# A change to a kernel

A Trainium2 kernel in Tile for eight cores. Each change is traced through the code before it is run; then its result is given, and at the end why.

## The reference

~~~python
import jax, jax.numpy as jnp
from jax import lax
import numpy as np
D_MODEL = 2048
BATCH = 1
SEQ = 256
DEPTH = 1
N_MIXERS = 2
N_A_LAYERS = (DEPTH + N_MIXERS - 1) // N_MIXERS
N_B_LAYERS = DEPTH // N_MIXERS
HGRN_EXPAND = 128
HGRN_HEADS = D_MODEL // HGRN_EXPAND
HGRN_KEY_DIM = HGRN_HEADS * HGRN_EXPAND
HGRN_HEAD_V = D_MODEL // HGRN_HEADS
CHUNK = 64
CONV_WIDTH = 3
FFN_DIM = 5632
EPS = 1e-6
kernel_name = "bidir_hgrn2_shortconv_convffn_hybrid"
def rmsnorm(x, w):
    x32 = x.astype(jnp.float32)
    y = x32 * lax.rsqrt(jnp.mean(x32 * x32, axis=-1, keepdims=True) + EPS)
    return (y * w.astype(jnp.float32)).astype(x.dtype)
def dwconv3(z, w):
    L = z.shape[1]
    zp = jnp.pad(z, ((0, 0), (1, 1), (0, 0)))
    return w[0] * zp[:, :L] + w[1] * zp[:, 1:L + 1] + w[2] * zp[:, 2:]
def chunked_gated_recurrence(q, k, log_f, v):
    N, H, L, K = q.shape
    V = v.shape[-1]
    n_chunks = L // CHUNK
    def to_chunks(t):
        return t.reshape(N, H, n_chunks, CHUNK, t.shape[-1]).transpose(2, 0, 1, 3, 4)
    causal_in_chunk = jnp.tril(jnp.ones((CHUNK, CHUNK), dtype=bool))[:, :, None]
    def step(S, inp):
        qi, ki, gi, vi = inp
        b = jnp.cumsum(gi, axis=2)
        inter = jnp.einsum('nhtk,nhkv->nhtv', qi * jnp.exp(b), S)
        diff = b[:, :, :, None, :] - b[:, :, None, :, :]
        decay = jnp.exp(jnp.where(causal_in_chunk, diff, -jnp.inf))
        scores = jnp.einsum('nhtk,nhsk,nhtsk->nhts', qi, ki, decay)
        intra = jnp.einsum('nhts,nhsv->nhtv', scores, vi)
        b_last = b[:, :, -1]
        k_dec = ki * jnp.exp(b_last[:, :, None, :] - b)
        S_new = jnp.exp(b_last)[..., None] * S + jnp.einsum('nhck,nhcv->nhkv', k_dec, vi)
        return S_new, inter + intra
    S0 = jnp.zeros((N, H, K, V), jnp.float32)
    _, o = lax.scan(step, S0, (to_chunks(q), to_chunks(k), to_chunks(log_f), to_chunks(v)))
    return o.transpose(1, 2, 0, 3, 4).reshape(N, H, L, V)
def hgrn2_mixer(h, w_in, w_out, g_norm_w, lb_fwd, lb_bwd):
    B_, L, _ = h.shape
    K, D = HGRN_KEY_DIM, D_MODEL
    u = h @ w_in
    q, f_f, f_b, v, g = jnp.split(u, [K, 2 * K, 3 * K, 3 * K + D], axis=-1)
    q = jax.nn.silu(q)
    def gates(f_raw, lb):
        f = lb + (1.0 - lb) * jax.nn.sigmoid(f_raw.astype(jnp.float32))
        return 1.0 - f, jnp.log(f)
    k_f, lf_f = gates(f_f, lb_fwd)
    k_b, lf_b = gates(f_b, lb_bwd)
    def heads(t, d):
        return t.reshape(t.shape[0], L, HGRN_HEADS, d).transpose(0, 2, 1, 3).astype(jnp.float32)
    rev = lambda t: t[:, ::-1]
    qs = heads(jnp.concatenate([q, rev(q)], axis=0), HGRN_EXPAND)
    ks = heads(jnp.concatenate([k_f, rev(k_b)], axis=0), HGRN_EXPAND)
    ls = heads(jnp.concatenate([lf_f, rev(lf_b)], axis=0), HGRN_EXPAND)
    vs = heads(jnp.concatenate([v, rev(v)], axis=0), HGRN_HEAD_V)
    o = chunked_gated_recurrence(qs, ks, ls, vs)
    o = o[:B_] + o[B_:, :, ::-1]
    o = o.transpose(0, 2, 1, 3)
    gh = g.reshape(B_, L, HGRN_HEADS, HGRN_HEAD_V)
    o = rmsnorm(o, g_norm_w) * jax.nn.silu(gh.astype(jnp.float32))
    return o.reshape(B_, L, D).astype(h.dtype) @ w_out
def short_conv_mixer(h, w_in, w_conv, w_out):
    u = h @ w_in
    gate_b, gate_c, x_in = jnp.split(u, 3, axis=-1)
    z = dwconv3(gate_c * x_in, w_conv)
    return (gate_b * z) @ w_out
def conv_ffn(h, w_in, w_conv, w_out):
    up = dwconv3(h @ w_in, w_conv)
    gate, val = jnp.split(up, 2, axis=-1)
    return (jax.nn.silu(gate) * val) @ w_out
def setup_float32(seed: int = 0) -> dict:
    key = jax.random.key(0)
    ks = jax.random.split(key, 16)
    D, K, F = D_MODEL, HGRN_KEY_DIM, FFN_DIM
    nrm = lambda k, shape, scale: jax.random.normal(k, shape, jnp.float32) * scale
    return {
        "x": nrm(ks[0], (BATCH, SEQ, D), 1.0),
        "hgrn_w_in": nrm(ks[1], (N_A_LAYERS, D, 3 * K + 2 * D), D ** -0.5),
        "hgrn_w_out": nrm(ks[2], (N_A_LAYERS, D, D), D ** -0.5),
        "hgrn_gnorm": 1.0 + nrm(ks[3], (N_A_LAYERS, HGRN_HEAD_V), 0.02),
        "hgrn_lower_bounds": nrm(ks[4], (2, N_A_LAYERS, K), 1.0),
        "sconv_w_in": nrm(ks[5], (N_B_LAYERS, D, 3 * D), D ** -0.5),
        "sconv_w_conv": nrm(ks[6], (N_B_LAYERS, CONV_WIDTH, D), CONV_WIDTH ** -0.5),
        "sconv_w_out": nrm(ks[7], (N_B_LAYERS, D, D), D ** -0.5),
        "ffn_w_in": nrm(ks[8], (DEPTH, D, 2 * F), D ** -0.5),
        "ffn_w_conv": nrm(ks[9], (DEPTH, CONV_WIDTH, 2 * F), CONV_WIDTH ** -0.5),
        "ffn_w_out": nrm(ks[10], (DEPTH, F, D), F ** -0.5),
        "norm_pre_mix": 1.0 + nrm(ks[11], (DEPTH, D), 0.02),
        "norm_post_mix": 1.0 + nrm(ks[12], (DEPTH, D), 0.02),
        "norm_pre_ffn": 1.0 + nrm(ks[13], (DEPTH, D), 0.02),
        "norm_post_ffn": 1.0 + nrm(ks[14], (DEPTH, D), 0.02),
    }
def reference_float32(x, hgrn_w_in, hgrn_w_out, hgrn_gnorm, hgrn_lower_bounds,
              sconv_w_in, sconv_w_conv, sconv_w_out,
              ffn_w_in, ffn_w_conv, ffn_w_out,
              norm_pre_mix, norm_post_mix, norm_pre_ffn, norm_post_ffn):
    lb = jnp.cumsum(jax.nn.softmax(hgrn_lower_bounds.astype(jnp.float32), axis=1), axis=1)
    lb = lb - lb[:, :1]
    for i in range(DEPTH):
        j = i // N_MIXERS
        h = rmsnorm(x, norm_pre_mix[i])
        if i % N_MIXERS == 0:
            m = hgrn2_mixer(h, hgrn_w_in[j], hgrn_w_out[j], hgrn_gnorm[j], lb[0, j], lb[1, j])
        else:
            m = short_conv_mixer(h, sconv_w_in[j], sconv_w_conv[j], sconv_w_out[j])
        x = x + rmsnorm(m, norm_post_mix[i])
        h = rmsnorm(x, norm_pre_ffn[i])
        x = x + rmsnorm(conv_ffn(h, ffn_w_in[i], ffn_w_conv[i], ffn_w_out[i]), norm_post_ffn[i])
    return x
_drawn_inputs = setup_float32
def setup_float32(seed=0):
    import zlib
    import numpy as np
    out = dict(_drawn_inputs(seed))
    spreads = {}
    factors = {'hgrn_gnorm': 3.392, 'norm_post_mix': 3.532, 'norm_pre_ffn': 3.352, 'norm_post_ffn': 4.829}
    for name, (base, spread) in spreads.items():
        noise = np.random.default_rng([zlib.crc32(name.encode()), seed]).standard_normal(out[name].shape)
        drawn = base * np.exp(spread * noise) if base else spread * noise
        out[name] = __import__('jax').numpy.asarray(drawn.astype(out[name].dtype))
    for name, factor in factors.items():
        out[name] = (out[name] * factor).astype(out[name].dtype)
    return out
def setup_inputs():
    return {k: jnp.asarray(v).astype(jnp.bfloat16) for k, v in setup_float32(0).items()}
def reference(**inputs):
    out = reference_float32(**{k: v.astype(jnp.float32) for k, v in inputs.items()})
    return jax.tree.map(lambda v: v.astype(jnp.bfloat16), out)
~~~

## The kernel

This version passes the check below. Parts that the changes do not touch are left out, as marked.

~~~python
import contextlib
import dataclasses
import ml_dtypes
import numpy as np
import concourse.bass as bass
import concourse.tile as tile
from concourse import mybir
BF = mybir.dt.bfloat16
F32 = mybir.dt.float32
AF = mybir.ActivationFunctionType
ALU = mybir.AluOpType
AX = mybir.AxisListType
GROUPS = [list(range(8))]
D = 2048
SEQ = 256
FFN = 5632
FL = FFN // 8
EPS = 1e-6
BIG = 1e19
HALVES = ((0, 129), (129, 127))
NJ = (65, 127)
JS = (2, 1)
LEVELS = ((0, 0), (1, 1), (2, 2), (3, 3), (5, 4), (6, 5), (7, 6))
NWARM = 7
HOLDS = ((), (17,), (21,), (19,))
def input_shard_spec():
    cores = ("core_a", "core_b", "hbm")
    return {
        "hgrn_w_out": (None, None, cores),
        "ffn_w_out": (None, None, cores),
        "norm_post_mix": (None, cores),
        "norm_post_ffn": (None, cores),
    }
# ... lines 34 to 36 left out
    def fill(slot, h, parity):
        for col in range(128):
            blk = col // h
            lo, hi = blk * h, blk * h + h
            odd = (blk % 2) if parity is None else parity
            out[(t >= lo) & (t <= col) if odd else (t > col) & (t < hi), slot, col] = 1.0
# ... lines 43 to 65 left out
def _parity_table():
    p = np.zeros((8, 128, 2), np.float32)
    for r in range(8):
        p[r, :, 0] = r % 2
        p[r, :, 1] = 1 - r % 2
    return p
def kernel(tc: tile.TileContext, ins: dict, outs: list) -> None:
# ... lines 73 to 84 left out
    mult, add = ALU.mult, ALU.add
    sync_edge = mybir.DependencyInfo(mybir.DependencyClass.Sync, mybir.DependencyReason.DATA)
    with (
        tc.tile_pool(name="const", bufs=1) as cst,
        tc.tile_pool(name="keep", bufs=1) as kp,
        tc.psum_pool(name="banks", bufs=1) as pp,
    ):
        turns = {}
        def bank(b, shape, dt, name):
            if not isinstance(b, int):
                turns[b] = turns.get(b, -1) + 1
                b = b[turns[b] % len(b)]
            return pp.tile(shape, dt, name=name, tag=f"bank{b}")
        ET = mybir.EngineType
        TR, DB, ZB, XB = (6, 7), (4, 5, 1), (3, 0, 4, 5, 1, 2), (6, 7, 4, 3, 5)
        ident = cst.tile([128, 128], BF, name="ident")
        rowsA = cst.tile([16, 128], BF, name="rowsA")
        rowsN = cst.tile([16, 128], BF, name="rowsN")
        rowsB = cst.tile([5, 128], BF, name="rowsB")
        rowsC = cst.tile([6, FL], BF, name="rowsC")
        segt = cst.tile([128, 2, 9, 128], BF, name="segt")
        mskt = cst.tile([128, 5 * 32 + 256], BF, name="mskt")
        nwb = cst.tile([128, 256], BF, name="nwb")
        par = cst.tile([128, 2], F32, name="par")
        epst = cst.tile([128, 1], F32, name="epst")
        dmask = cst.tile([128, 128], F32, name="dmask")
        mean1 = cst.tile([128, 1], BF, name="mean1")
        mean2 = cst.tile([128, 1], BF, name="mean2")
        onesb = cst.tile([128, 128], BF, name="onesb")
        onesf = cst.tile([128, 128], F32, name="onesf")
        zero = cst.tile([128, 512], BF, name="zero")
        colsA = cst.tile([128, 16], F32, name="colsA")
        colsN = cst.tile([128, 16], F32, name="colsN")
        colsB = cst.tile([128, 5], F32, name="colsB")
        w12 = cst.tile([128, 2], F32, name="w12")
        cols2 = cst.tile([128, 7, 6], F32, name="cols2")
        colsm = cst.tile([128, 3], F32, name="colsm")
        xT = kp.tile([128, 16, SEQ], BF, name="xT")
        xoT = kp.tile([128, 2, SEQ], BF, name="xoT")
        wO1 = kp.tile([128, 16, 256], BF, name="wO1")
        wFA = kp.tile([128, 16, 2, 384], BF, name="wFA")
        wFB = kp.tile([128, 16, 2, 320], BF, name="wFB")
        wFm = kp.tile([128, 16, 2, 64], BF, name="wFm")
        wG = kp.tile([128, 8, 5, 256], BF, name="wG")
        wG2 = kp.tile([128, 4, 256], BF, name="wG2")
        malls = [kp.tile([128, 2, 8, (T + 1) // 2 * 2], BF, name=f"mall{hf}") for hf, (_, T) in enumerate(HALVES)]
        stalls = [kp.tile([128, 8, 8], F32, name=f"stall{hf}") for hf in range(2)]
        stalla = kp.tile([128, 8, 2], F32, name="stalla")
        msta = kp.tile([128, 2], F32, name="msta")
        msts = [kp.tile([128, 2, 4], F32, name=f"mst{hf}") for hf in range(2)]
        mms = [kp.tile([128, 2, (T + 1) // 2 * 2], BF, name=f"mm{hf}") for hf, (_, T) in enumerate(HALVES)]
        sps = [kp.tile([128, 2, 4, T], BF, name=f"sp{hf}") for hf, (_, T) in enumerate(HALVES)]
        YS = (((0, 130), (128, 128)), ((0, 66), (66, 64), (128, 128)))
        yall = [[kp.tile([128, 8, n], BF, name=f"yall{hd}{i}") for i, (_, n) in enumerate(YS[hd])] for hd in range(2)]
        def rsqrt(dst, src, scale=1.0):
            return nc.scalar.activation(dst, src, AF.Abs_reciprocal_sqrt, scale=scale, bias=epst[0 : src.shape[0], :])
        def table(name):
            tc.keep_in_program_order(nc.scalar.preload_act_table_set(name))
        RSQRT = "abs_reciprocal_sqrt_and_small"
        xv = x2d.rearrange("(g p) d -> p g d", p=128)
        wv = w_in.rearrange("(c p) (s n) -> p c s n", p=128, s=5)
        def stat_mm(pst, hf, ct, ks, first):
            t0, T = HALVES[hf]
            nj = NJ[hf]
            for j in range(JS[hf]):
                lo = 0 if j == 0 else T - nj
                for k in ks:
                    nc.tensor.matmul(pst[0:nj, j, k : k + 1], sps[hf][:, ct, k, lo : lo + nj], (mean2 if k == 1 else mean1)[:], start=first and j == 0 and k == ks[0], stop=ct == 1, skip_group_check=True)
        def ffw(c, j):
            if j < 10:
                w, k = (wFA, j % 5) if j % 5 < 3 else (wFB, j % 5 - 3)
                return w[:, c, j // 5, k * 128 : k * 128 + 128]
            return wFm[:, c].rearrange("p s n -> p (s n)")
        def pair(jj):
            return (jj, jj + 5) if jj < 5 else (10,)
        T0 = HALVES[0][1]
        PARTS = ((0, 66), (66, T0 - 66))
        TA = T0
        pbs, bs = [], [kp.tile([128, TA], F32, name="b0")]
        def input_term(k, cs):
            for c in cs:
                if c == 0:
                    pbs.append(bank(4, [128, 136], F32, f"pb{k}"))
                nc.tensor.matmul(pbs[k][:, 0:TA], ffw(c, pair(k)[1]), xT[:, c, 0:TA], start=c == 0, stop=c == 15, skip_group_check=True)
        with tc.tile_pool(name="stage1", bufs=1) as s1:
            E = [[s1.tile([128, 3, n, 256], BF, name=f"E{i}{p}") for p, n in enumerate((4, 5))] for i in range(2)]
            wA = s1.tile([128, 16, 2, 256], BF, name="wA")
            wB = s1.tile([128, 16, 256], BF, name="wB")
            wC = s1.tile([128, 16, 2, 256], BF, name="wC")
            wCf = wC[:].rearrange("p c s n -> p (c s n)").rearrange("p (a g n) -> p a g n", a=2, g=2)
            xr = [wCf[:, 0, g, :] for g in range(2)]
            def load_x(eng, lo, n):
                eng.dma_start(wCf[:, 0, :, lo * 256 : (lo + n) * 256], xv[:, :, lo * 256 : (lo + n) * 256])
            def load_w(dst, s, i):
                nc.sync.dma_start(dst, wv[:, 4 * i : 4 * i + 4, s, bass.ds(pid * 256, 256)])
# ... lines 180 to 198 left out
            def hold(i, ins):
                tc.add_manual_dep(wfd[i].ins, ins.ins.name, sync_edge, reason="exchange first")
# ... lines 201 to 216 left out
            def pick(ap, h, odd):
                return ap.rearrange("p d (b two h) -> p d b two h", two=2, h=h)[:, :, :, odd, :]
# ... lines 219 to 228 left out
            xw0 = s1.tile([128, 16, SEQ], BF, name="xw0")
            ssqh = cst.tile([128, 2, 2], F32, name="ssqh")
            ssq0 = cst.tile([128, 2], F32, name="ssq0")
            r0 = cst.tile([128, 2], F32, name="r0")
            nr0 = cst.tile([128, 2], F32, name="nr0")
            wAf = wA[:].rearrange("p c s n -> p (c s n)")
            wBf = wB[:].rearrange("p c n -> p (c n)")
            L = wAf[:, 0:1024].rearrange("p (g n) -> p g n", g=2)
# ... lines 237 to 240 left out
            S = [s1.tile([128, 3, 256], BF, name=f"S{i}") for i in range(2)]
            dgr = s1.tile([128, 2, 128], BF, name="dgr")
            r0b = s1.tile([128, 256], F32, name="r0b")
            kd = s1.tile([128, 2, 256], BF, name="kd")
            AT = wBf[:, 1024:2048].rearrange("p (a b c) -> p a b c", a=2, b=2)
            spread = [s1.tile([128, 2, 4, 32], BF, name=f"spread{i}") for i in range(2)]
            comp = s1.tile([128, 2, 2, 32], BF, name="comp")
            sq = [s1.tile([128, 256], BF, name=f"sq{i}") for i in range(2)]
            rs = [scr[:, 2048 + 256 * i : 2304 + 256 * i] for i in range(2)]
            yt = [scr[:, 256 * i : 256 * i + 256] for i in range(2)]
            ysb = [s1.tile([128, SEQ], BF, name=f"ysb{i}") for i in range(2)]
            with tc.tile_pool(name="tmp", bufs=2) as tp:
# ... lines 253 to 256 left out
                def gates(cs):
                    for c in cs:
                        for g in range(2):
                            nc.tensor.matmul(pf[g][:], xw0[:, c, g * 128 : g * 128 + 128], wA[:, c].rearrange("p s n -> p (s n)"), start=c == 0, stop=c == 15)
                region = contextlib.ExitStack()
                region.enter_context(tc.manual_schedule(engines={ET.PE, ET.Activation, ET.DVE}))
                if True:
                    pts = []
                    def turn(k):
                        pt = bank(XB, [128, 2, 256], BF, "pt")
                        pts.append(pt)
                        for cc in range(2):
                            for g in range(2):
                                c = 2 * k + cc
                                nc.tensor.transpose(pt[:, cc, g * 128 : g * 128 + 128], xr[g][:, c * 128 : c * 128 + 128], ident[:])
                    def scaled_x(dst, cols, k):
                        for cc in range(2):
                            c = 2 * k + cc
                            nc.vector.tensor_scalar(dst[:, c, :], pts[k][:, cc, :], cols[:, c : c + 1], None, mult)
                    def columns(dst, rows, n):
                        p = bank(0, [128, 16], BF, "pr")
                        nc.tensor.transpose(p[:, 0:n], rows[:], ident[0:n, 0:n])
                        nc.vector.tensor_copy(dst[:], p[:, 0:n])
# ... lines 280 to 326 left out
                for i in range(16, len(wfd)):
                    tc.add_manual_dep(wfd[i].ins, wfd[i - (4 if i < 23 else 6 if i < 32 else 3)].ins.name, sync_edge, reason="short queue")
                es = {}
                def proj(dst, w, lo, hi):
                    for i in range(lo, hi):
                        c, hd = i // 2, i % 2
                        nc.tensor.matmul(dst[:, hd, :], w(c)[:, hd * 128 : hd * 128 + 128], xw0[:, c, :], start=i == 0, stop=c == 15, skip_group_check=True)
# ... lines 334 to 347 left out
                def scaled_v():
                    for hd, g, pv in vs_ready:
                        nc.scalar.mul(vs[:, g, hd * 128 : hd * 128 + 128], pv[:, g, :], r0[:, g : g + 1])
                    vs_ready.clear()
                left = [128]
                def fill(n, it=[]):
                    n = max(0, min(n, left[0]))
                    left[0] -= n
                    if not it:
                        it.append(work())
                    while n > 0:
                        n -= next(it[0])
                def scaled(i, ps):
                    zz, e = (scr[:, k : k + 512].rearrange("p (h n) -> p h n", h=2) for k in (512 * i, 2048 + 512 * i))
                    nc.vector.tensor_mul(zz, ps[:], r0b[:].unsqueeze(1).to_broadcast([128, 2, 256]))
                    return zz, e
                def silu_q():
                    zz, e = es["q"] = scaled(0, pq)
                    nc.scalar.activation(e, zz, AF.Exp, scale=-1.0)
                    nc.vector.tensor_scalar(e, e, BIG, 1.0, ALU.min, add)
                def Ev(hd, slot):
                    return E[hd][slot > 3][:, :, slot - 4 * (slot > 3), :]
                def decay(hd, i):
                    part, d, g = i // 4, i // 2 % 2, i % 2
                    lo, n = (4 + g, 4) if part else (1, 3)
                    pd = bank(DB, [128, 4, 128], F32, "pd")
                    nc.tensor.matmul(pd[:, 0:n], L[:, g, d * 256 + hd * 128 : d * 256 + hd * 128 + 128], segt[:, d, lo : lo + n, :], start=True, stop=True)
                    nc.scalar.activation(E[hd][part][:, 2 - 2 * d, lo - 4 * part : lo - 4 * part + n, g * 128 : g * 128 + 128], pd[:, 0:n], AF.Exp, scale=-1.0)
                def keys(hd):
                    pk = bank(TR, [128, 2, 256], BF, "pk")
                    for d in range(2):
                        for g in range(2):
                            nc.tensor.transpose(pk[:, 1 - d, g * 128 : g * 128 + 128], kr[:, g, d * 256 + hd * 128 : d * 256 + hd * 128 + 128], ident[:])
                    nc.vector.tensor_copy(S[hd][:, 0:3:2, :], pk[:])
                    nc.gpsimd.tensor_add(kd[:, hd, :], S[hd][:, 0, :], S[hd][:, 2, :])
                def queries(hd):
                    zz, e = es["q"]
                    nc.vector.tensor_mul(S[hd][:, 1, :], zz[:, hd], e[:, hd])
                def nearest(hd):
                    row = [128, 2, 256]
                    qb = S[hd][:, 1:2, :].to_broadcast(row)
                    v = Ev(hd, 0)
                    for odd in range(2):
                        nc.gpsimd.tensor_copy(pick(v[:, 1:2, :], 1, odd), pick(S[hd][:, 2 - 2 * odd : 3 - 2 * odd, :], 1, odd))
                    nc.vector.tensor_mul(v[:, 0:3:2, :], S[hd][:, 0:3:2, :], qb)
                    nc.vector.tensor_sub(v[:, 0:3:2, :], qb, v[:, 0:3:2, :])
                def fold(hd, part):
                    for slot, lvl in LEVELS[1:4] if part == 0 else LEVELS[4:]:
                        h = 1 << lvl
                        eng = nc.gpsimd if slot in (6, 7) else nc.vector
                        for odd in range(2):
                            o = slice(odd, odd + 2) if h < 32 else slice(0, 3, 2)
                            eng.tensor_mul(pick(Ev(hd, slot)[:, o, :], h, odd), pick(Ev(hd, slot)[:, 0:3:2, :], h, odd), pick(S[hd][:, 1 - odd : 3 - odd, :], h, odd))
                    if part:
                        for slot, odd in ((4, 0), (8, 1)):
                            c = odd * 128
                            nc.vector.tensor_mul(Ev(hd, slot)[:, 0:3:2, c : c + 128], Ev(hd, slot)[:, 0:3:2, c : c + 128], S[hd][:, 1 - odd : 3 - odd, c : c + 128])
# ... lines 405 to 417 left out
                def near_sum(hd, pc):
                    prod = tp.tile([128, 2, 5, 32], BF, name="prod", tag="prod")
                    nc.vector.tensor_mul(prod[:], pc[:], mskt[:, 0:160].rearrange("p (l t) -> p l t", t=32).unsqueeze(1).to_broadcast([128, 2, 5, 32]))
                    with nc.allow_low_precision("masked terms, one per row"):
                        nc.vector.tensor_reduce(comp[:, hd], prod[:].rearrange("p g l t -> p g t l"), AX.X, add)
                    nc.vector.tensor_mul(spread[hd][:], comp[:, hd].unsqueeze(2).to_broadcast([128, 2, 4, 32]), mskt[:, 288:416].rearrange("p (j t) -> p j t", j=4).unsqueeze(1).to_broadcast([128, 2, 4, 32]))
# ... lines 424 to 438 left out
                def far_copy(hd, pa):
                    nc.scalar.copy(AT[:, hd].rearrange("p a b -> p (a b)")[:, 128:384], pa[:].rearrange("p a b -> p (a b)")[:, 128:384])
                def far_sum(hd, pa):
                    paf = pa[:].rearrange("p a b -> p (a b)")
                    af = AT[:, hd].rearrange("p a b -> p (a b)")
                    ad = af.rearrange("p (a b) -> p a b", b=128)[:, 0:4:3, :]
                    pd_ = paf.rearrange("p (a b) -> p a b", b=128)[:, 0:4:3, :]
                    nc.vector.tensor_mul(ad, pd_, mskt[:, 160:288].unsqueeze(1).to_broadcast([128, 2, 128]))
                    nc.vector.tensor_add(ad, ad, spread[hd][:].rearrange("p g j t -> p g (j t)"))
                def heads_out(hd, sg, cs=slice(0, 256)):
                    nc.tensor.matmul(po[hd][:, cs], vs[:, sg, hd * 128 : hd * 128 + 128], AT[:, hd, sg, cs], start=sg == 0, stop=sg == 1, skip_group_check=True)
                def head_square(hd, cs=slice(0, 256)):
                    nc.scalar.activation(sq[hd][:, cs], po[hd][:, cs], AF.Square, scale=128**-0.5)
                def head_gate(hd, cs=slice(0, 256)):
                    nc.vector.scalar_tensor_tensor(yt[hd][:, cs], po[hd][:, cs], colsB[:, 4:5], Gt[:, hd, cs], mult, mult)
                def head_mean(hd, pn, cs=slice(0, 256)):
                    nc.tensor.matmul(pn[:, cs], onesb[:], sq[hd][:, cs], start=True, stop=True)
                def send_y(hd, i):
                    lo, n = YS[hd][i]
                    ya = yall[hd][i][:]
                    last = i == len(YS[hd]) - 1
                    y0 = 130 if last else lo
                    yi = nc.vector.tensor_mul(ysb[hd][:, y0 : lo + n], yt[hd][:, y0 : lo + n], rs[hd][:, y0 : lo + n])
                    for k in HOLDS[hd] if last else ():
                        hold(k, yi)
                    with tc.collective(replica_groups=GROUPS, shared_outs=[ya], sems=1, stream=f"y{hd}{i}") as cc:
                        inc = cc.remote_dma_broadcast_einops(ya, ysb[hd][:, lo : lo + n], remote_sem=cc.sems[0], repeat="R p t -> S p R t")
                        cc.wait_inc(cc.sems[0], inc, acquire=[ya])
                YC = (slice(0, 130), slice(130, 256))
                with region:
# ... lines 469 to 484 left out
                    for g in range(2):
                        nc.scalar.activation(uv[g], uv[g], AF.Exp, scale=-1.0)
                        if g == 0:
                            nc.scalar.copy(r0b[:], prb[:])
                        nc.vector.scalar_tensor_tensor(kr[:, g, :], ev[g], BIG, uv[g], ALU.min, mult)
                    wq = lambda c: wB[:, c, :]
                    pg = bank(0, [128, 2, 256], F32, "pg")
# ... lines 492 to 515 left out
                    for i in range(8):
                        fill(6 if i < 4 else 4)
                        decay(1, i)
                        if i == 3:
                            nearest(1)
                            fold(1, 0)
                    for hf, (t0, T) in enumerate(HALVES):
                        nc.gpsimd.tensor_mul(sps[hf][:, :, 3, :], xoT[:, :, t0 : t0 + T], xoT[:, :, t0 : t0 + T])
                    fill(64 - 128 + left[0])
# ... lines 525 to 564 left out
                    input_term(0, range(7, 16))
                    for i, cs in enumerate(YC):
                        pn = bank(TR, [128, 256], F32, "pn")
                        head_mean(1, pn, cs)
                        rsqrt(rs[1][:, cs], pn[:, cs])
                    pr2 = bank(0, [128, 7, 8], BF, "pr2")
                    for j in range(7):
                        lo = j * 128 if j < 6 else 576
                        n = min(128, FL - lo)
                        nc.tensor.transpose(pr2[0:n, j, 0:6], rowsC[:, lo : lo + n], ident[0:6, 0:6])
                    for k in range(3):
                        send_y(1, k)
                    nc.scalar.copy(bs[0][:], pbs[0][:, 0:TA])
                    nc.vector.tensor_copy(cols2[:, 0:5, :], pr2[:, 0:5, 0:6])
                    nc.vector.tensor_copy(colsm[0:64, :], pr2[0:64, 5, 0:6:2])
                    nc.vector.tensor_copy(colsm[64:128, :], pr2[64:128, 6, 1:6:2])
        with (
            tc.tile_pool(name="stage2", bufs=1) as s2,
            tc.tile_pool(name="tmp2", bufs=2) as tp,
        ):
            x1o = s2.tile([128, 2, SEQ], BF, name="x1o")
            z = s2.tile([128, 11, SEQ + 2], BF, name="z")
            acts, aalls = [], []
            for hf, (t0, T) in enumerate(HALVES):
                acts.append(s2.tile([128, 6, 128], BF, name=f"act{hf}"))
                aalls.append(s2.tile([128, 8, 6, 128], BF, name=f"aall{hf}"))
            if True:
                mws = [s2.tile([128, 2, T], BF, name=f"mw{hf}") for hf, (_, T) in enumerate(HALVES)]
                pms = [[bank(((1, 2), (3, 0))[hf][ct], [128, 136], F32, f"pm{hf}") for ct in range(2)] for hf in range(2)]
                def mview(hf):
                    return malls[hf][:, :, :, 0 : HALVES[hf][1]].rearrange("p h r t -> p r h t")
                def warm(n):
                    pw = bank(TR, [128, 512], F32, "pw")
                    for i in range(n):
                        nc.tensor.matmul(pw[:], zero[:, 0:128], zero[:], start=True, stop=True)
                def wout(head, hf, ct, rs=range(8), part=None):
                    t0, T = HALVES[hf]
                    ya, lo, a, n = yall[head][-1 if hf else 0], hf, 0, T
                    if part is not None:
                        ya, (a, n) = yall[1][part], PARTS[part]
                    for r in rs:
                        nc.tensor.matmul(pms[hf][ct][:, a : a + n], wO1[:, 2 * r + head, ct * 128 : ct * 128 + 128], ya[:, r, lo : lo + n], start=head + r == 0, stop=head == 1 and r == 7, skip_group_check=True)
                firsts, ahead = [], []
                def payload(hf, ct):
                    T = HALVES[hf][1]
                    msg = mms[hf][:, ct, 0:T]
                    if ct == 0:
                        firsts.append(nc.vector.tensor_scalar(msg, pms[hf][ct][:, 0:T], w12[:, ct : ct + 1], None, mult))
                    else:
                        late = nc.scalar.mul(msg, pms[hf][ct][:, 0:T], w12[:, ct : ct + 1])
                        tc.add_manual_dep(late.ins, (firsts[hf] if hf else ahead[0]).ins.name, sync_edge, reason="message order")
                def send_m(hf, ct, n):
                    mm, mall = mms[hf][:, ct : ct + n], malls[hf][:, ct : ct + n]
                    with tc.collective(replica_groups=GROUPS, shared_outs=[mall], sems=1, stream=f"m{hf}{ct}") as cc:
                        inc = cc.remote_dma_broadcast_einops(mall, mm, remote_sem=cc.sems[0], repeat="R p c t -> S p c R t")
                        cc.wait_inc(cc.sems[0], inc, acquire=[mall])
                def square(hf, ct):
                    pm = pms[hf][ct][:, 0 : HALVES[hf][1]]
                    nc.scalar.activation(sps[hf][:, ct, 0, :], pm, AF.Square)
                def weigh(hf, ct):
                    pm, wp = pms[hf][ct][:, 0 : HALVES[hf][1]], colsB[:, ct : ct + 1]
                    if ct == 0:
                        return nc.vector.tensor_scalar(mws[hf][:, ct, :], pm, wp, None, mult)
                    else:
                        nc.scalar.mul(mws[hf][:, ct, :], pm, wp)
                def cross(hf, ct):
                    t0, T = HALVES[hf]
                    sp, mw = sps[hf], mws[hf]
                    nc.vector.tensor_mul(sp[:, ct, 2, :], mw[:, ct, :], mw[:, ct, :])
                    nc.vector.tensor_mul(sp[:, ct, 1, :], mw[:, ct, :], xoT[:, ct, t0 : t0 + T])
                psts = {}
                def stats(hf, ks=range(4)):
                    psts[hf] = bank(TR, [128, 2, 4], F32, "pst")
                    for ct in range(2):
                        stat_mm(psts[hf], hf, ct, ks, ct == 0)
                def share(hf, early=False):
                    nj = NJ[hf]
                    mst, pst, stall = msts[hf], psts[hf], stalls[hf]
# ... lines 643 to 659 left out
                for hf, (t0, T) in enumerate(HALVES):
                    J, nj = JS[hf], NJ[hf]
                    st_.append(s2.tile([nj, J, 4], F32, name=f"st{hf}"))
                    rr_.append(s2.tile([nj, 2, J], F32, name=f"rr{hf}"))
                    dg1_.append(s2.tile([nj, J, nj], BF, name=f"dg1{hf}"))
                    dg2_.append(s2.tile([nj, J, nj], BF, name=f"dg2{hf}"))
                    r1b_.append(s2.tile([128, T], BF, name=f"r1b{hf}"))
                    r2s.append(s2.tile([128, T], F32, name=f"r2{hf}"))
                    h2s.append(s2.tile([128, 16, T], BF, name=f"h2{hf}"))
                def full_sum(hf):
                    nj = NJ[hf]
                    k0 = 1 - hf
                    return nc.vector.tensor_reduce(st_[hf][0:nj, :, k0:], stalls[hf][0:nj].rearrange("p r (j k) -> p j k r", j=2)[:, 0 : JS[hf], k0:], AX.X, add)
                def norm_a(hf):
                    t0, T = HALVES[hf]
                    nj = NJ[hf]
                    st, rr, dg1 = st_[hf], rr_[hf], dg1_[hf]
                    if hf == 0:
                        nc.vector.tensor_reduce(st[0:nj, :, 0], stalla[0:nj].rearrange("p r j -> p j r"), AX.X, add)
                    else:
                        full_sum(hf)
                    diag(dg1, hf, st[:, :, 0])
                    if hf:
                        rsqrt(rr[0:nj, 0, :], st[0:nj, :, 0])
                def diag(dg, hf, v):
                    nj = NJ[hf]
                    for j in range(JS[hf]):
                        nc.scalar.activation(dg[0:nj, j, 0:nj], dmask[0:nj, 0:nj], AF.Abs_reciprocal_sqrt, bias=v[0:nj, j : j + 1])
                def spread_out(hf, dg, ones):
                    t0, T = HALVES[hf]
                    nj = NJ[hf]
                    pb = bank(TR, [128, T], F32, "pb")
                    for j in range(JS[hf]):
                        lo = 0 if j == 0 else T - nj
                        nc.tensor.matmul(pb[:, lo : lo + nj], ones[0:nj, :], dg[0:nj, j, 0:nj], start=True, stop=True, skip_group_check=True)
                    return pb
                def norm_a2(hf):
                    pb = spread_out(hf, dg1_[hf], onesb)
                    if hf == 0:
                        first_piece(pb)
                    nc.scalar.copy(r1b_[hf][:], pb[:])
                def first_piece(pb):
                    for c in range(2):
                        nc.vector.tensor_mul(h2s[0][:, c, :], mview(0)[:, 0, c, :], pb[:])
                    for c in range(2):
                        nc.vector.tensor_add(h2s[0][:, c, :], h2s[0][:, c, :], xT[:, c, 0:T0])
                def norm_b(hf):
                    nj = NJ[hf]
                    st, rr = st_[hf], rr_[hf]
                    q1, q2 = rr[0:nj, 0, :], rr[0:nj, 1, :]
                    if hf == 0:
                        rsqrt(q1, st[0:nj, :, 0])
                        full_sum(0)
                    nc.gpsimd.tensor_mul(q2, st[0:nj, :, 2], q1)
                    nc.gpsimd.tensor_add(q2, q2, st[0:nj, :, 1])
                    nc.gpsimd.tensor_mul(q2, q2, q1)
                    nc.gpsimd.tensor_add(q2, q2, st[0:nj, :, 3])
                    diag(dg2_[hf], hf, rr[:, 1, :])
                def piece(hf, r, n, rb=None):
                    t0, T = HALVES[hf]
                    hv = h2s[hf][:, 2 * r : 2 * r + 2 * n, :]
                    nc.vector.tensor_mul(hv.rearrange("p (r h) t -> p r h t", h=2), mview(hf)[:, r : r + n], (rb or r1b_[hf])[:].unsqueeze(1).unsqueeze(1).to_broadcast([128, n, 2, T]))
                    nc.vector.tensor_add(hv, hv, xT[:, 2 * r : 2 * r + 2 * n, t0 : t0 + T])
                def resid(hf):
                    t0, T = HALVES[hf]
                    nc.gpsimd.tensor_mul(x1o[:, :, t0 : t0 + T], mws[hf][:], r1b_[hf][:].unsqueeze(1).to_broadcast([128, 2, T]))
                    nc.gpsimd.tensor_add(x1o[:, :, t0 : t0 + T], x1o[:, :, t0 : t0 + T], xoT[:, :, t0 : t0 + T])
                def norm_c(hf):
                    t0, T = HALVES[hf]
                    nj = NJ[hf]
                    pb = spread_out(hf, dg2_[hf], onesb)
                    nc.scalar.copy(r2s[hf][:], pb[:])
                def mixed(i):
                    nc.scalar.copy(wFm[:, 4 * i : 4 * i + 4], wFB[:, 4 * i : 4 * i + 4, :, 256:320])
                def tap(j, t):
                    return cols2[:, j % 5, 2 * t + j // 5 : 2 * t + j // 5 + 1] if j < 10 else colsm[:, t : t + 1]
                def glue(hf, jj):
# ... lines 737 to 739 left out
                    cv = [tp.tile([128, 2, 128], BF, name=f"cv{t}", tag=f"cv{t}", bufs=3) for t in range(3)]
                    for i, j in enumerate(js):
                        for t in range(2):
                            nc.scalar.mul(cv[t][:, i, :], z[:, j, a0 + t : a0 + t + 128], tap(j, t))
                        nc.vector.tensor_scalar(cv[2][:, i, :], z[:, j, a0 + 2 : a0 + 130], tap(j, 2), None, mult)
                    nc.vector.tensor_add(cv[0][:, 0:n], cv[0][:, 0:n], cv[1][:, 0:n])
                    nc.vector.tensor_add(cv[0][:, 0:n], cv[0][:, 0:n], cv[2][:, 0:n])
                    s = tp.tile([128, 128], BF, name="sg", tag="sg", bufs=3)
# ... lines 748 to 750 left out
                    else:
                        nc.scalar.activation(s[64:128, :], cv[0][0:64, 0, :], AF.Silu)
                        for i in range(2):
                            nc.vector.scalar_tensor_tensor(a[64 * i : 64 * i + 64, 5, :], s[64:128, :], par[64:128, 1 - i : 2 - i], cv[0][64:128, 0, :], mult, mult)
                def send(hf, j0, j1):
                    a, al = acts[hf], aalls[hf]
                    with tc.collective(replica_groups=GROUPS, shared_outs=[al[:, :, j0:j1, :]], sems=1, stream=f"a{hf}{j0}") as cc:
                        inc = cc.remote_dma_broadcast_einops(al[:, :, j0:j1, :], a[:, j0:j1, :], remote_sem=cc.sems[0], repeat="R p j t -> S p R j t")
                        cc.wait_inc(cc.sems[0], inc, acquire=[al[:, :, j0:j1, :]])
                def scale_rows(hf, jj, pz):
                    t0, T = HALVES[hf]
                    js = pair(jj)
                    n = len(js)
                    nc.vector.tensor_mul(z[:, js[0] : js[-1] + 1 : 5, 1 + t0 : 1 + t0 + T], pz[:, 0:n, 0:T], r2s[hf][:].unsqueeze(1).to_broadcast([128, n, T]))
                def up(hf, jj):
                    T = HALVES[hf][1]
                    pz = bank(ZB, [128, 2, 136], F32, "pz")
                    for i, j in enumerate(pair(jj)):
                        for c in range(16):
                            nc.tensor.matmul(pz[:, i, 0:T], ffw(c, j), h2s[hf][:, c, :], start=c + i == 0, stop=c == 15, skip_group_check=True)
                    scale_rows(hf, jj, pz)
                    glue(hf, jj)
                order = contextlib.ExitStack()
                order.enter_context(tc.manual_schedule(engines={ET.PE}))
                with tc.manual_schedule(engines={ET.Activation, ET.DVE}):
# ... lines 776 to 789 left out
                    stats(0, range(1))
                    share(0, True)
                    weigh(0, 1)
                    payload(0, 1)
# ... lines 794 to 808 left out
                    def mixer_term(ct, rs):
                        for r in rs:
                            nc.tensor.matmul(pa[:, 1, 0:TA], ffw(2 * r + ct, pair(0)[1]), mview(0)[:, r, ct, 0:TA], start=ct + r == 0, stop=ct == 1 and r == 7, skip_group_check=True)
                    mixer_term(0, range(8))
                    stats(0, range(1, 4))
# ... lines 814 to 819 left out
                    def part(cs):
                        for c in cs:
                            nc.tensor.matmul(pa[:, 0, 0:T0], ffw(c, pair(0)[0]), h2s[0][:, c, :], start=False, stop=c == 15, skip_group_check=True)
                            for k in range(2):
                                for i, j in enumerate(pair(1 + k)):
                                    nc.tensor.matmul(pz[k][:, i, 0:T0], ffw(c, j), h2s[0][:, c, :], start=c + i == 0, stop=c == 15, skip_group_check=True)
                    piece(0, 1, 1)
                    part(range(0, 2))
# ... lines 828 to 846 left out
                    za = s2.tile([128, TA], F32, name="za")
# ... lines 848 to 857 left out
                with order:
# ... lines 859 to 868 left out
                    a5s = [s2.tile([128, 4, 128], BF, name=f"a5{hf}") for hf in range(2)]
                    def merge(hf):
                        nc.vector.tensor_add(a5s[hf][:], aalls[hf][:, 0:8:2, 5, :], aalls[hf][:, 1:8:2, 5, :])
                    for jj in range(3):
                        up(1, jj)
                    x1r = s2.tile([128, 2, 256], BF, name="x1r")
                    x1all = s2.tile([128, 8, 2, 256], BF, name="x1all")
                    for g in range(2):
                        px = bank(TR, [128, 2, 128], BF, "px")
                        for ct in range(2):
                            nc.tensor.transpose(px[:, ct, :], x1o[:, ct, g * 128 : g * 128 + 128], ident[:])
                        nc.vector.tensor_copy(x1r[:, g, :], px[:].rearrange("p a b -> p (a b)"))
                    with tc.collective(replica_groups=GROUPS, shared_outs=[x1all[:]], sems=1, stream="x1") as cc:
                        inc = cc.remote_dma_broadcast_einops(x1all[:], x1r[:], remote_sem=cc.sems[0], repeat="R p g t -> S p R g t")
                        cc.wait_inc(cc.sems[0], inc, acquire=[x1all[:]])
                    send(1, 0, 3)
                    merge(0)
# ... lines 886 to 889 left out
                fins = [s2.tile([128, 2, 8, 65], F32, name=f"fin{hf}") for hf in range(2)]
                fms = s2.tile([128, 1], F32, name="fms")
                fss = s2.tile([128, 8, 1], F32, name="fss")
                bias = [s2.tile([128, 1], F32, name=f"bias{hf}") for hf in range(2)]
                r3s = [s2.tile([128, 1], F32, name=f"r3{hf}") for hf in range(2)]
                ov = out[0].rearrange("(g p) (r n) -> p g r n", p=128, r=8)
                def down(hf, cs, pf2, js):
                    al = aalls[hf]
                    for j in js:
                        for r in range(8 if j < 5 else 4):
                            if j < 5:
                                nc.tensor.matmul(pf2[:], al[:, r, j, :], wG[:, r, j, cs], start=j + r == 0, stop=False)
                            else:
                                nc.tensor.matmul(pf2[:], a5s[hf][:, r, :], wG2[:, r, cs], start=False, stop=r == 3)
                def ship(buf, msg, name, pat):
                    with tc.collective(replica_groups=GROUPS, shared_outs=[buf], sems=1, stream=name) as cc:
                        inc = cc.remote_dma_broadcast_einops(buf, msg, remote_sem=cc.sems[0], repeat=pat)
                        cc.wait_inc(cc.sems[0], inc, acquire=[buf])
                def power(hf, cs, pf2):
# ... lines 909 to 912 left out
                    msg = s2.tile([128, 1 + w], F32, name=f"msg{hf}{cs.start}")
                    fin = fins[hf][:, n]
                    jk = tp.tile([128, 128], BF, name="jk", tag="jk")
# ... lines 916 to 918 left out
                    if last:
                        tc.add_manual_dep(sqi.ins, sent[-1].ins.name, sync_edge, reason="message order")
# ... lines 921 to 924 left out
                def first_sum(hf):
                    v = fins[hf][:, 0 : 1 + hf, :, 0:1]
                    fs = nc.vector.tensor_reduce(bias[hf][:], v.rearrange("p n r o -> p (n r o)") if hf == 0 else v, AX.XYZW if False else AX.XYZ, add) if hf else nc.vector.tensor_reduce(bias[hf][:], fins[hf][:, 0, :, 0:1].rearrange("p r o -> p (r o)"), AX.X, add)
                    nc.vector.tensor_scalar(bias[hf][:], bias[hf][:], EPS, None, add)
                    for o in outs0[1:] if hf else ():
                        tc.add_manual_dep(o.ins, fs.ins.name, sync_edge, reason="exchange first")
                def finish(hf):
                    r3 = r3s[hf]
                    nc.vector.tensor_reduce(r3[:], (fss[:] if hf else fins[hf][:, 1, :, 0:1]).rearrange("p r o -> p (r o)"), AX.X, add)
                    nc.scalar.activation(r3[:], r3[:], AF.Abs_reciprocal_sqrt, bias=bias[hf][:])
                def combine(hf, between, final):
                    r3 = r3s[hf]
                    ob = tp.tile([128, 8, 256], BF, name="ob", tag="ob")
                    def scaled(eng, lo, hi):
                        eng(ob[:, lo:hi, :].rearrange("p r (n t) -> p n r t", n=2), fins[hf][:, :, lo:hi, 1:65].bitcast(BF), r3[:])
                    vmul = lambda o, i, sc: nc.vector.tensor_scalar(o, i, sc, None, mult)
                    def plus(eng, lo, hi):
                        eng.tensor_add(ob[:, lo:hi, :], ob[:, lo:hi, :], x1all[:, lo:hi, hf, :])
                    def store(lo, hi):
                        outs0.append(nc.sync.dma_start(ov[:, hf, lo:hi, :], ob[:, lo:hi, :]))
                    scaled(nc.scalar.mul, 7, 8)
                    scaled(nc.scalar.mul, 5, 7)
                    plus(nc.gpsimd, 7, 8)
                    for lo, hi in ((0, 2), (2, 4)):
                        scaled(vmul, lo, hi)
                        plus(nc.vector, lo, hi)
                        store(lo, hi)
                        if lo == 0:
                            between()
                    plus(nc.vector, 5, 7)
                    store(5, 8)
                    final()
                    pcs.extend(residual())
                    first_sum(1)
                    finish(1)
                    scaled(vmul, 4, 5)
                    plus(nc.vector, 4, 5)
                    store(4, 5)
                def residual():
                    pcs = [bank(TR, [128, 2, 256], F32, "pcs") for _ in range(2)]
                    for i in range(2):
                        nc.tensor.matmul(pcs[i][:], ident[:], x1all[:, 3 + 2 * i : 5 + 2 * i, 1, :], start=True, stop=False, skip_group_check=True)
                    return pcs
                def combine_last(pcs):
                    r3 = r3s[1]
                    ob = tp.tile([128, 8, 256], BF, name="ob", tag="ob")
                    dgo = s2.tile([128, 128], BF, name="dgo")
                    fv1 = fins[1][:, :, :, 1:65].bitcast(BF)
                    obv = ob[:].rearrange("p r (n t) -> p n r t", n=2)
                    def store(lo, hi):
                        return tc.keep_in_program_order(nc.sync.dma_start(ov[:, 1, lo:hi, :], ob[:, lo:hi, :]))
                    nc.vector.tensor_scalar(dgo[:], ident[:], r3[:], None, mult)
                    for i in range(2):
                        lo = 3 + 2 * i
                        for n in range(2):
                            nc.tensor.matmul(pcs[i][:, :, 128 * n : 128 * n + 128], dgo[:], fv1[:, n, lo : lo + 2, :], start=False, stop=n == 1, skip_group_check=True)
                    nc.gpsimd.tensor_scalar(obv[:, :, 7:8, :], fv1[:, :, 7:8, :], r3[:], None, mult)
                    nc.gpsimd.tensor_add(ob[:, 7:8, :], ob[:, 7:8, :], x1all[:, 7:8, 1, :])
                    rows = ((0, 1), (1, 3))
                    for lo, hi in rows:
                        nc.vector.tensor_scalar(obv[:, :, lo:hi, :], fv1[:, :, lo:hi, :], r3[:], None, mult)
                    for lo, hi in rows:
                        nc.vector.tensor_add(ob[:, lo:hi, :], ob[:, lo:hi, :], x1all[:, lo:hi, 1, :])
                        if lo == 0:
                            store(0, 1)
                    nc.scalar.copy(ob[:, 3:5, :], pcs[0][:])
                    store(1, 3)
                    store(3, 5)
                    nc.scalar.copy(ob[:, 5:7, :], pcs[1][:])
                    store(5, 8)
                with tc.manual_schedule(engines={ET.PE, ET.Activation, ET.DVE}):
                    outs0 = []
                    c0 = [slice(0, 128), slice(128, 256)]
                    c1 = [slice(0, 128), slice(128, 192), slice(192, 256)]
                    pf2 = [bank(TR, [128, 128], F32, "pf2") for _ in c0]
                    for js in (range(5), range(5, 6)):
                        for cs, pf in zip(c0, pf2):
                            down(0, cs, pf, js)
                    for cs, pf in zip(c0, pf2):
                        power(0, cs, pf)
                    merge(1)
                    p1 = [bank(ZB, [128, cs.stop - cs.start], F32, "pf2") for cs in c1]
                    for cs, pf in zip(c1, p1):
                        down(1, cs, pf, range(6))
                    first_sum(0)
                    finish(0)
                    power(1, c1[0], p1[0])
                    pcs = []
                    combine(0, lambda: power(1, c1[1], p1[1]), lambda: power(1, c1[2], p1[2]))
                    combine_last(pcs)
~~~

## The check

Each version is built for the chip and then run in the instruction-level simulator with its race detector on. The run must end, and the outputs must be finite and agree with the reference within bounds. A version can fail by a data race, a semaphore race, a deadlock, NaN or inf, wrong values, a read of memory that it has not written, or a refusal by the build. The simulator fills memory that was never written with NaN and refuses most reads of bytes that still belong to an earlier tile. Tile gives a tile its slot at its first write; tiles of one tag take their slots in the order in which the code first writes them, while other ready work may be reordered; a deadlock over slots is found when the kernel is built. The race detector takes semaphore waits and drains, with what follows from them, as order. Queue order serves between TensorE's matmuls and transposes, except in the row-tile case below; on another engine it does not order a compute instruction's write after an earlier compute instruction's read, whatever the distance. It also counts as data races, when nothing orders them, two engines on one PSUM bank and 32-partition quadrant, reads included; two matmuls from different row tiles of one tiling mode into one bank and quadrant; and two Pool instructions in which different Q7 cores both read or both write the same 16 partitions, the cores being counted from each operand's start partition. A wait on an engine's compute instruction covers its earlier compute instructions. Most reads of SBUF or PSUM bytes last written under another tensor's name are refused, padding included.

## Change 1, to the kernel above

~~~diff
--- before.py
+++ after.py
@@ -960,10 +960,11 @@
                     scaled(vmul, 4, 5)
                     plus(nc.vector, 4, 5)
                     store(4, 5)
+                PR = ((4, 5), (5, 7))
                 def residual():
                     pcs = [bank(TR, [128, 2, 256], F32, "pcs") for _ in range(2)]
-                    for i in range(2):
-                        nc.tensor.matmul(pcs[i][:], ident[:], x1all[:, 3 + 2 * i : 5 + 2 * i, 1, :], start=True, stop=False, skip_group_check=True)
+                    for i, rows in enumerate((slice(4, 8, 3), slice(5, 7))):
+                        nc.tensor.matmul(pcs[i][:], ident[:], x1all[:, rows, 1, :], start=True, stop=False, skip_group_check=True)
                     return pcs
                 def combine_last(pcs):
                     r3 = r3s[1]
@@ -974,21 +975,22 @@
                     def store(lo, hi):
                         return tc.keep_in_program_order(nc.sync.dma_start(ov[:, 1, lo:hi, :], ob[:, lo:hi, :]))
                     nc.vector.tensor_scalar(dgo[:], ident[:], r3[:], None, mult)
-                    for i in range(2):
-                        lo = 3 + 2 * i
+                    for i, (lo, hi) in enumerate(PR):
                         for n in range(2):
-                            nc.tensor.matmul(pcs[i][:, :, 128 * n : 128 * n + 128], dgo[:], fv1[:, n, lo : lo + 2, :], start=False, stop=n == 1, skip_group_check=True)
-                    nc.gpsimd.tensor_scalar(obv[:, :, 7:8, :], fv1[:, :, 7:8, :], r3[:], None, mult)
-                    nc.gpsimd.tensor_add(ob[:, 7:8, :], ob[:, 7:8, :], x1all[:, 7:8, 1, :])
-                    rows = ((0, 1), (1, 3))
-                    for lo, hi in rows:
-                        nc.vector.tensor_scalar(obv[:, :, lo:hi, :], fv1[:, :, lo:hi, :], r3[:], None, mult)
-                    for lo, hi in rows:
-                        nc.vector.tensor_add(ob[:, lo:hi, :], ob[:, lo:hi, :], x1all[:, lo:hi, 1, :])
-                        if lo == 0:
-                            store(0, 1)
-                    nc.scalar.copy(ob[:, 3:5, :], pcs[0][:])
-                    store(1, 3)
+                            nc.tensor.matmul(pcs[i][:, 0 : hi - lo, 128 * n : 128 * n + 128], dgo[:], fv1[:, n, lo:hi, :], start=False, stop=n == 1, skip_group_check=True)
+                        if i == 0:
+                            nc.tensor.matmul(pcs[0][:, 1, 128:256], dgo[:], fv1[:, 1, 7, :], start=False, stop=True, skip_group_check=True)
+                    x1v = x1all[:, :, 1, :].rearrange("p r (n t) -> p n r t", n=2)
+                    def fused(r):
+                        nc.vector.scalar_tensor_tensor(obv[:, :, r, :], fv1[:, :, r, :], r3[:], x1v[:, :, r, :], mult, add)
+                    nc.gpsimd.tensor_scalar(obv[:, 0, 7, :], fv1[:, 0, 7, :], r3[:], None, mult)
+                    nc.gpsimd.tensor_add(obv[:, 0, 7, :], obv[:, 0, 7, :], x1v[:, 0, 7, :])
+                    for r in range(4):
+                        fused(r)
+                        if r in (0, 2):
+                            store(r // 2, r + 1)
+                    nc.scalar.copy(ob[:, 4:5, :], pcs[0][:, 0:1, :])
+                    nc.scalar.copy(obv[:, 1, 7, :], pcs[0][:, 1, 128:256])
                     store(3, 5)
                     nc.scalar.copy(ob[:, 5:7, :], pcs[1][:])
                     store(5, 8)
~~~

### Trace

1. The diff, hunk by hunk.
- `PR = ((4, 5), (5, 7))` is a new Python tuple.
- `residual()` changes its moving operand from rows 3:5 and 5:7 to `slice(4, 8, 3)` and `slice(5, 7)` of `x1all[:, rows, 1, :]`. The PSUM tags stay `bank6`/`bank7`.
- The `dgo` matmuls now go by `PR`, with output `pcs[i][:, 0 : hi - lo, ...]`. One extra matmul goes to `pcs[0][:, 1, 128:256]`.
- `x1v` and `fused(r)` replace the DVE scale and add pairs. They touch rows 0 to 3 of `ob`.
- The Pool pair shrinks to the first 128 columns of row 7.
- ACT copies row 4 and the second half of row 7 out of `pcs[0]`. The stores are re-timed.
- No pool, tag, tile or collective is added.

2. `residual()`. `slice(4, 8, 3)` gives rows 4 and 7, count ceil(4/3) = 2, and the last index 7 is below 8. The operand is [128, 2, 256]: row step 3·512 = 1536 elements, then 256 contiguous. It has 512 moving columns, and the output is 512 fp32 = 2 KiB, one bank. Stepped slices already occur, for example `aalls[hf][:, 0:8:2, 5, :]`. Only the free dimension is stepped, so partitions still come from dim 0. Afterwards `pcs[0][:, 0]` holds x1 row 4, `pcs[0][:, 1]` x1 row 7, and `pcs[1]` rows 5 and 6. The operand is legal.

3. Accumulation trips in `combine_last`.
- i = 0, (lo, hi) = (4, 5): for n = 0 the output is `pcs[0][:, 0:1, 0:128]` and the operand `fv1[:, 0, 4:5, :]`, both [128, 1, 128]. For n = 1 it is columns 128:256 with `fv1[:, 1, 4:5, :]`.
- Extra: `pcs[0][:, 1, 128:256]` with `fv1[:, 1, 7, :]`, both [128, 128].
- i = 1, (5, 7): `pcs[1][:, 0:2, ...]` with `fv1[:, n, 5:7, :]`, both [128, 2, 128], as before.

Does the extra matmul add or overwrite? The Trainium skill's PSUM page says a matmul without `first_mm` adds where the written bit is set. The residual matmul, `start=True` over all 512 columns, set every bit of the bank, and no later `start=True` goes to this tile. Row 7 half 1 therefore becomes x1 + r3·fin, which is what the output needs. The lhsT `dgo` is diagonal, so the product scales each partition by r3.

4. `stop` flags. The n = 1 matmul of row 4 has `stop=True`, and the extra one follows into the same bank, also `stop=True`. Does the early stop matter? On trn2 `last_mm` has no effect, and `skip_group_check=True` is on each of these matmuls. `pcs[0][:, 1, 0:128]` keeps bare x1 and no line reads it. Nothing goes wrong here.

5. PSUM collision. ACT's `nc.scalar.copy(ob[:, 4:5, :], pcs[0][:, 0:1, :])` reads columns that the extra matmul does not write, but in the same bank and all four quadrants. Could ACT start after the row 4 matmuls while the extra one runs? Its columns are disjoint, so dependencies by address alone would leave a gap. The framework tracks dependencies within a PSUM tensor by bank and serializes same-bank pairs of two engines. The extra matmul is traced before the copy and inside the i = 0 trip, so the copy waits for it. After that no PE instruction writes `pcs[0]`. The i = 1 matmuls go to the other tag of TR, since `bank(TR, ...)` advances by one per call. The two ACT reads of `pcs[0]` are on one engine. The collision question is settled by that bank-level order.

6. `fused(r)`. `obv[:, :, r, :]` is [128, 2, 128]. `fv1` is `fins[1][:, :, :, 1:65].bitcast(BF)` = [128, 2, 8, 128], so its slice is [128, 2, 128]. `x1v` splits 256 into n = 2, t = 128 after index 1 has dropped the group dimension: [128, 2, 8, 128], slice [128, 2, 128]. All three agree. Arithmetic: (fin·r3) + x1, the same formula as the removed `tensor_scalar` and `tensor_add`, with one rounding fewer. Is the operand set legal on VectorE? There are two SBUF tensors and an fp32 [128, 1] pointer, all starting at partition 0, so no quadrant mismatch arises. `scalar_tensor_tensor` with a column scalar is already in use in `head_gate`.

7. Row coverage. Trip r = 0: `fused(0)`, `store(0, 1)`. r = 1: `fused(1)`. r = 2: `fused(2)`, `store(1, 3)`. r = 3: `fused(3)`, no store. Then ACT writes row 4 and the second half of row 7, then `store(3, 5)`; ACT writes rows 5 and 6, then `store(5, 8)`. Rows stored: 0; 1, 2; 3, 4; 5, 6, 7. Each lies in one store. Writers: 0 to 3 DVE, 4 to 6 ACT, 7 columns 0:128 Pool (`obv[:, 0, 7, :]`), 7 columns 128:256 ACT (`obv[:, 1, 7, :]`). No byte of `ob` reaches DRAM unwritten.

8. Pool pair. `tensor_scalar` then an in-place `tensor_add` on [128, 128], all operands in SBUF from partition 0. Each Q7 core keeps its own 16 partitions, so no two cores share one. The read of the first result by the second is a dependency tracked on the `ob` tile. Pool and ACT write disjoint column ranges of row 7; a coarser tracker would only add an edge from Pool to ACT, and Pool waits on nothing that ACT does later.

9. Order and waits. On PE: `dgo` matmuls of `pcs[0]`, the extra one, then `pcs[1]`. They need `dgo` from DVE and `fins[1]` including the last `power` piece. DVE: `dgo`, then four fused operations, none needing PE or ACT beyond `r3`. ACT: three copies after PE. SP: four stores in program order, each after writers that precede it in the code. Is there a cycle? No instruction here waits for a store. With the removed block went DVE's intermediate write and in-place re-read, together with their waits; each store now depends on the fused operation directly.

10. Slots. `ob` is the second tile of a tag with `bufs=2`, so it takes the free slot and cannot block. `dgo`, `r3s` and `fins` are untouched. `PR` is bound before `combine_last` runs.

11. Left out: part of `power`, which fills `fins[1]`. The old code read all rows of `fv1`, rows 4 and 7 included, so the change reads no new bytes of it; row 7 merely moves partly to PE, and the tracked receive on `fins` covers that read.

12. Weighing. No fault was found. The riskiest access is ACT's read of `pcs[0][:, 0:1, :]` beside the extra matmul in one bank; it closes because that matmul is issued before the copy and same-bank pairs within a PSUM tensor are serialized. The bf16 rounding of r3 in `dgo` now reaches half of row 7, as it already did rows 3 to 6, which is small. The forecast is that the version passes.

Verdict before the run: it passes the check (chance of passing: 93 in 100).

### Result

The version passed the check.

## Why change 1 passed

A near version gave wrong values:

~~~text
AssertionError: relative error 1.519793e-01 > 2e-2
assert 0.15197928819360493 < 0.02
~~~

From that version to this one:

~~~diff
--- before.py
+++ after.py
@@ -964,7 +964,6 @@
                 def residual():
                     pcs = [bank(TR, [128, 2, 256], F32, "pcs") for _ in range(2)]
-                    for i, (lo, hi) in enumerate(PR):
-                        nc.tensor.matmul(pcs[i][:, 0 : hi - lo, :], ident[:], x1all[:, lo:hi, 1, :], start=True, stop=False, skip_group_check=True)
-                    nc.tensor.matmul(pcs[0][:, 1, 128:256], ident[:], x1all[:, 7, 1, 128:256], start=True, stop=False, skip_group_check=True)
+                    for i, rows in enumerate((slice(4, 8, 3), slice(5, 7))):
+                        nc.tensor.matmul(pcs[i][:], ident[:], x1all[:, rows, 1, :], start=True, stop=False, skip_group_check=True)
                     return pcs
                 def combine_last(pcs):
~~~

The place most easily broken is `pcs[0]`, which now collects rows 4 and 7 in one PSUM bank. The rule comes from the Trainium skill's PSUM page: a matmul with `first_mm` clears the written bits of the whole 2 KiB bank in the quadrants it writes, and a later matmul without it overwrites where the bit is clear.

Here `enumerate((slice(4, 8, 3), slice(5, 7)))` loads both rows with a single `start=True` matmul over all 512 columns. Every bit is set, and the later `start=False` matmuls of r3·fin add to the residual.

The near version used two `start=True` matmuls on that bank: one into `pcs[0][:, 0 : hi - lo, :]` for row 4, then one into `pcs[0][:, 1, 128:256]` for row 7. The second cleared the bits of row 4's 256 columns. The `dgo` matmuls of row 4 then overwrote x1 instead of adding to it, so output row 4 of the second token group lost its residual. That is finite and wrong, which fits `relative error 1.519793e-01`. The message does not name the columns. `pcs[1]` had one `start=True` in both versions.

The trace in hindsight. The forecast was right. Step 3 decided it: the residual matmul with `start=True` over all 512 columns set the bits, and no later `start=True` reaches that tile. Recounted, 2 rows × 256 columns × 4 bytes fill 2048 bytes, one bank, and the rows, shapes and stores of steps 2, 6 and 7 agree with the code. One sentence overreaches: step 9 says that each store depends on a fused operation, but `store(5, 8)` follows only ACT and Pool writes, and `store(3, 5)` also waits for ACT's copy of row 4; the order stays sound. The final weighing put the risk on ACT's read of `pcs[0][:, 0:1, :]`; the near version shows that the single bank-wide start was the more fragile point. Step 11 leaned on the left-out part of `power`. The pass settles steps 4 and 5 for the simulator; no chip run is shown.

To carry over. When several row pieces are packed into one PSUM bank and seeded by matmuls, check that only the first matmul into that bank and quadrant carries `start=True`, and that no second start lies between a seed and the matmul that must add to it.
